# A change to a kernel

A Trainium2 kernel in raw Bass. Each change is traced through the code before it is run; then its result is given, and at the end why.

## The inputs

From the reference program:

~~~python
D_MODEL = 1024
BATCH = 1
SEQ = 512
DEPTH = 2
N_MIXERS = 4
DN_ALPHA = (2.0 * DEPTH) ** 0.25
DN_BETA = (8.0 * DEPTH) ** -0.25
LN_EPS = 1e-5
GDN_HEADS = 8
GDN_DK = D_MODEL // GDN_HEADS
GDN_DV = D_MODEL // GDN_HEADS
GDN_CONV = 4
GDN_CHUNK = 64
RET_HEADS = 4
RET_DK = D_MODEL // RET_HEADS
RET_DV = 2 * D_MODEL // RET_HEADS
RET_CHUNK = 128
RET_ROPE_BASE = 10000.0
GMLP_CHUNK = 128
GMLP_WIDTH = 2 * D_MODEL
GMLP_GROUPS = 8
SB_HEADS = 16
SB_DH = D_MODEL // SB_HEADS
SB_BLOCK = 128
FFN_HIDDEN = ((8 * D_MODEL // 3 + 255) // 256) * 256
FFN_CONV = 3
F32 = jnp.float32
DEPTH_2 = 1
HG_HEADS = 4
HG_HD = 128
HG_WIDTH = HG_HEADS * HG_HD
HG_CHUNK = 64
NSA_HEADS = 8
NSA_KV_HEADS = 2
NSA_HD = 64
NSA_GROUP = NSA_HEADS // NSA_KV_HEADS
NSA_WIDTH = NSA_HEADS * NSA_HD
NSA_KV_WIDTH = NSA_KV_HEADS * NSA_HD
N_BRANCH = 3
CMP_BLOCK = 32
CMP_STRIDE = 16
CMP_HIDDEN = 256
SLC_BLOCK = 64
SLC_TOPK = 16
SLC_Q_CHUNK = 64
WIN = 512
WIN_Q_BLOCK = 128
ROPE_DIM = NSA_HD // 4
def setup_inputs(seed=0):
    out = dict(first_inputs(seed))
    for name, value in second_inputs(seed + 1).items():
        if name != "x":
            out[name + "_2"] = value
    return out
def setup_inputs(seed=0):
    import zlib
    import numpy as np
    out = dict(_drawn_inputs(seed))
    spreads = {}
    factors = {'cond_b': 8.0,
     'ada_b': 4.429,
     'ffn_conv_b': 8.0,
     'gdn_norm_w': 8.0,
     'norm1_g_2': 6.833,
     'hg_norm_g_2': 22.073,
     'q_norm_g_2': 93.804,
     'k_norm_g_2': 30.593,
     'pe_cmp_2': 200.0,
     'norm2_g_2': 20.198,
     'conv_b_2': 20.775}
    for name, (base, spread) in spreads.items():
        noise = np.random.default_rng([zlib.crc32(name.encode()), seed]).standard_normal(out[name].shape)
        drawn = base * np.exp(spread * noise) if base else spread * noise
        out[name] = __import__('jax').numpy.asarray(drawn.astype(out[name].dtype))
    for name, factor in factors.items():
        out[name] = (out[name] * factor).astype(out[name].dtype)
    return out
~~~

## The kernel

This version passes the check below. Parts that the changes do not touch are left out, as marked.

~~~python
from contextlib import ExitStack
import numpy as np
import concourse.bass as bass
from concourse import mybir
ACT = mybir.ActivationFunctionType
ALU = mybir.AluOpType
F32 = mybir.dt.float32
I32 = mybir.dt.int32
AX = mybir.AxisListType.X
P = 128
D = 1024
T = 512
KC = D // P
# ... lines 14 to 23 left out
NH, NG, ND = 8, 2, 64
CB, CS = 32, 16
NCMP = (T - CB) // CS + 1
# ... lines 27 to 33 left out
        self.n, self.plan, self.engine = 0, plan, engine
    def tick(self, *name):
        self.n += 1
        if name:
            self.plan[(self.engine, *name)] = self.n
        return 1
# ... lines 40 to 72 left out
def program(nc, dr, out, plan):
    loads = load_order()
    load_at = {key: n for n, key in enumerate(loads)}
    with ExitStack() as ctx:
# ... lines 77 to 80 left out
        B = [ctx.enter_context(nc.psum_tensor(f"bank{i}", [P, 512], F32)) for i in range(8)]
        B4 = [b[:, :].rearrange("p (i c) -> p i c", c=P) for b in B]
        pe_done, act_done, dve_done, pool_done = (sem(n) for n in ("pe_done", "act_done", "dve_done", "pool_done"))
# ... lines 84 to 93 left out
        PE, AC, DV, PO = (Steps(plan, e) for e in ("pe", "act", "dve", "pool"))
        DONE = {"pe": pe_done, "act": act_done, "dve": dve_done, "pool": pool_done}
        def at(*name):
            return plan.get(name, 1)
# ... lines 98 to 101 left out
        ident = sb("ident", [P, P])
# ... lines 103 to 113 left out
        gvec = sb("gvec", [P, 16])
# ... lines 115 to 120 left out
        def region(offset, *shape):
            size = int(np.prod(shape))
            v = arena[:, offset:offset + size]
            if len(shape) == 2:
                v = v.rearrange("p (a b) -> p a b", b=shape[1])
            if len(shape) == 3:
                v = v.rearrange("p (a b c) -> p a b c", b=shape[1], c=shape[2])
            return v
# ... lines 129 to 195 left out
        before, bias1 = small[:, 56:64], small[:, 48:56]
# ... lines 197 to 232 left out
        def act_first(act):
            act.wait_ge(vectors_in, 16 * N_VECTORS)
            nc.scalar.activation(evec[:, 1, :], cvec[:, 2, :], ACT.Silu).then_inc(act_done, AC.tick())
            for n in range(2):
                act.wait_ge(pe_done, at("pe", "cond", "rows", n))
                nc.scalar.activation(first_rows[n], B[n][:, :], ACT.Copy).then_inc(act_done, AC.tick("cond", "rows", n))
            act.wait_ge(dve_done, at("dve", "condition"))
            wide = before.rearrange("p (k o) -> p k o", o=1).to_broadcast([P, KC, 32])
            nc.scalar.activation(e32, wide, ACT.Silu).then_inc(act_done, AC.tick("e32"))
            nc.scalar.activation(evec[:, 0, :], before, ACT.Silu).then_inc(act_done, AC.tick("conditions"))
            for name, dst in (("wab", wab), ("gvec", gvec), ("sel", sel[0:GH]), ("gconv", gconv), ("ones", ones)):
                load(name, dst, gdn_in)
            for m in range(4):
                act.wait_ge(pe_done, at("pe", "first", "rows", m))
                nc.scalar.activation(first_rows[2 + m], B[4 + m][:, :], ACT.Copy).then_inc(act_done, AC.tick("first", "rows", m))
# ... lines 248 to 289 left out
        def dve_ada(dve, i, l, k0=0, k1=KC):
# ... lines 291 to 305 left out
            for k in range(k0, k1):
                if k == 0:
                    ins = nc.vector.tensor_scalar(acc, w[:, :, 0, :], evec[:, e, 0:1], None, ALU.mult)
                else:
                    dve.wait_ge(dve_done, ada_step[0])
                    ins = nc.vector.scalar_tensor_tensor(out=acc, in0=w[:, :, k, :], scalar=evec[:, e, k:k + 1], in1=acc,
# ... lines 312 to 331 left out
        def gdn_ahead(pe, s0, s1):
            for s in range(s0, min(s1, 7 * AHEAD_OUT)):
                n, k = s // 7, s % 7
                if k == 0:
                    if n >= 2:
                        pe.wait_ge(dve_done, at("dve", "gdn_out", "ahead", n - 2))
# ... lines 338 to 344 left out
                if k == 6:
                    ins.then_inc(pe_done, PE.tick("gdn_out", "ahead", n))
        def dve_ahead(dve, tag, i, n, bank):
            g = mod1 if i < 2 else mod
            dve.wait_ge(pe_done, at("pe", tag, "ahead", n))
            nc.vector.scalar_tensor_tensor(out=XT[:, n, :], in0=B[bank][:, :], scalar=g[:, i, 16 + n:17 + n], in1=XT[:, n, :],
                                           op0=ALU.mult, op1=ALU.add).then_inc(dve_done, DV.tick(tag, "ahead", n))
        def pe_gdn_out(pe):
# ... lines 353 to 355 left out
            for n in (4, 5):
                pe.wait_ge(dve_done, at("dve", tag, "ahead", n - 2))
# ... lines 358 to 540 left out
        def act_down(act, i, has_squares=True):
# ... lines 542 to 548 left out
            for p in range(KC // 2):
# ... lines 550 to 557 left out
                nc.scalar.activation(up_m1[0], B[p % 2][:, 0:TH], ACT.Copy).then_inc(act_done, AC.tick(tag, "m1", p))
                act.wait_ge(pe_done, at("pe", tag, "M7", p))
                nc.scalar.activation(up_m7, B[4 + p % 2][:, 0:TH], ACT.Copy).then_inc(act_done, AC.tick(tag, "m7", p))
# ... lines 561 to 589 left out
        def dve_down(dve, i, gate, mi, has_mean, has_squares=True):
# ... lines 591 to 593 left out
            def add(n, half, src, gated, name=None):
# ... lines 595 to 598 left out
                ins = nc.vector.scalar_tensor_tensor(out=x, in0=src, scalar=g[:, mi, gate + n:gate + n + 1], in1=x, op0=ALU.mult, op1=ALU.add)
# ... lines 600 to 703 left out
        def dve_layer_norm(dve, tag, stats, which, i, sc, sh, scaled):
# ... lines 705 to 724 left out
            for m, part in enumerate(parts):
# ... lines 726 to 730 left out
                nc.vector.tensor_tensor(x, x, wide(rstd, part), ALU.mult).then_inc(dve_done, DV.tick(tag, "normed", c, n0))
# ... lines 732 to 736 left out
        def dve_whole_norm(dve, tag):
# ... lines 738 to 741 left out
            for n in range(KC):
                nc.vector.tensor_tensor(XT[:, n, :], XT[:, n, :], B[2][:, :], ALU.subtract).then_inc(dve_done, DV.tick())
                if n == 3:
                    dve.wait_ge(act_done, at("act", tag, "rstd"))
                    dve.wait_ge(dve_done, DV.n)
                    for m in range(4):
                        nc.vector.tensor_tensor(XT[:, m, :], XT[:, m, :], rstd, ALU.mult).then_inc(dve_done, DV.tick(tag, "normed", m))
                if n > 3:
                    dve.wait_ge(dve_done, DV.n)
                    nc.vector.tensor_tensor(XT[:, n, :], XT[:, n, :], rstd, ALU.mult).then_inc(dve_done, DV.tick(tag, "normed", n))
# ... lines 752 to 754 left out
        def act_rsqrt(act, out_, src, eps):
            nc.scalar.activation(out_, src, ACT.Ln, bias=gvec[:, eps:eps + 1]).then_inc(act_done, AC.tick())
            act.wait_ge(act_done, AC.n)
            return nc.scalar.activation(out_, out_, ACT.Exp, scale=-0.5)
        def act_layer_norm(act, tag, stats, hooks):
# ... lines 760 to 767 left out
            for c, cols in enumerate(HALVES):
                for n in range(KC):
                    act.wait_ge(dve_done, at("dve", tag, "normed", c, n))
# ... lines 771 to 775 left out
        def act_square_norm(act, tag, stats):
# ... lines 777 to 782 left out
            for n in range(KC):
                act.wait_ge(dve_done, at("dve", tag, "normed", n))
# ... lines 785 to 789 left out
        def pool_layer_norm(pool, tag, after="modulated"):
# ... lines 791 to 797 left out
        def act_rms(act, tag, stats, hooks=None):
            begin(None, None, tag)
            if hooks is None:
                act.wait_ge(pe_done, at("pe", stats, "sums", KC - 1))
                act_rsqrt(act, rstd, B[3][:, :], 5).then_inc(act_done, AC.tick(tag, "rstd"))
                for n in range(KC):
                    act.wait_ge(dve_done, at("dve", tag, "normed", n))
                    nc.scalar.activation(HT[:, n, :], HT[:, n, :], ACT.Identity, bias=comb_v[:, 1, n:n + 1])\
                        .then_inc(act_done, AC.tick(tag, "modulated", n))
            else:
# ... lines 808 to 811 left out
                for c, cols in enumerate(HALVES):
                    for n in range(KC):
                        act.wait_ge(dve_done, at("dve", tag, "normed", c, n))
# ... lines 815 to 819 left out
        def dve_rms(dve, tag, which, sc, sh, affine=None):
            begin(None, None, tag)
            dve_combine(dve, which, 2, sc, sh, None)
            if affine is not None:
                dve.wait_ge(act_done, at("act", tag, "rstd"))
                dve.wait_ge(dve_done, DV.n)
                for n in range(KC):
                    dve.wait_ge(pool_done, at("pool", affine, "affine", n))
                    nc.vector.scalar_tensor_tensor(out=HT[:, n, :], in0=XT[:, n, :], scalar=comb_v[:, 0, n:n + 1], in1=rstd,
                                                   op0=ALU.mult, op1=ALU.mult).then_inc(dve_done, DV.tick(tag, "normed", n))
            else:
                dve.wait_ge(dve_done, DV.n)
                for c, cols in enumerate(HALVES):
                    dve.wait_ge(act_done, at("act", tag, "rstd", c))
                    for n in range(KC):
                        nc.vector.scalar_tensor_tensor(out=HT[:, n, cols], in0=XT[:, n, cols], scalar=comb_v[:, 0, n:n + 1], in1=rstd[:, cols],
                                                       op0=ALU.mult, op1=ALU.mult).then_inc(dve_done, DV.tick(tag, "normed", c, n))
# ... lines 837 to 880 left out
        def dve_up(dve, i):
# ... lines 882 to 899 left out
            def taps(j, out_, src, half, name):
                dve.wait_ge(act_done, at("act", tag, name, j))
                for m in range(1, 3):
# ... lines 903 to 906 left out
                    last.then_inc(dve_done, DV.tick(tag, "conv" if half == 0 else "conv_u", j))
# ... lines 908 to 915 left out
            def ada(j, half):
                first_blocks = {1: (0, 0, 2), 2: (0, 2, 5), 3: (0, 5, 8), 7: (1, 0, 4), 8: (1, 4, 8)}
                step = 2 * j + half - 1
# ... lines 919 to 959 left out
        def act_keep_m1(act, i, j):
# ... lines 961 to 964 left out
            nc.scalar.activation(up_kept(j), up_bank(j)[:, 0:TH], ACT.Copy).then_inc(act_done, AC.tick(tag, "m1", j))
# ... lines 966 to 968 left out
        def act_up(act, i):
# ... lines 970 to 982 left out
            def keep_m7(j):
# ... lines 984 to 986 left out
                nc.scalar.activation(up_m7, B[2 + j % 2][:, 0:TH], ACT.Copy).then_inc(act_done, AC.tick(tag, "m7", j))
            for j in range(FC + 1):
# ... lines 989 to 996 left out
                if j:
                    act.wait_ge(dve_done, at("dve", tag, "conv", j - 1))
                    nc.scalar.activation(ffn_y[:, (j - 1) % 2, :], ffn_y[:, (j - 1) % 2, :], ACT.Silu).then_inc(act_done, AC.tick(tag, "gate", j - 1))
# ... lines 1000 to 1041 left out
        def pe_gdn(pe):
# ... lines 1043 to 1099 left out
            def vtok(h):
# ... lines 1101 to 1104 left out
                pe.wait_ge(act_done, at("act", "gdn", "silu", h, 2))
# ... lines 1106 to 1122 left out
            for h in range(GH):
# ... lines 1124 to 1129 left out
                def ahead(n0, n1):
                    if h + 2 < GH:
                        pe_dense4(pe, ("gdn", h + 2), n0, n1)
                    elif h + 1 == GH:
                        gdn_ahead(pe, 24 + n0, 24 + n1)
# ... lines 1135 to 1185 left out
                nc.tensor.matmul(B[5][:, 0:P], G["kd4"][:, 0, :], G["U4"][:, 0, :], start=True, stop=True).then_inc(pe_done, PE.tick("gdn", "kv", h, 0))
# ... lines 1187 to 1190 left out
                for i in range(1, NT):
# ... lines 1192 to 1199 left out
                    if i < NT - 1:
                        nc.tensor.matmul(B[5][:, 0:P], G["kd4"][:, i, :], gdn_vn[:, i % 2, :], start=True, stop=True)\
                            .then_inc(pe_done, PE.tick("gdn", "kv", h, i))
# ... lines 1203 to 1212 left out
        def act_gdn(act):
# ... lines 1214 to 1218 left out
            nc.scalar.activation(S1[0:GH, :], B[3][0:GH, :], ACT.Abs, bias=gvec[0:GH, 2:3]).then_inc(act_done, AC.tick())
            nc.scalar.activation(S2[0:GH, :], B[3][0:GH, :], ACT.Relu, bias=gvec[0:GH, 2:3]).then_inc(act_done, AC.tick())
# ... lines 1221 to 1223 left out
            nc.scalar.activation(small[0:GH, 40:41], gvec[0:GH, 1:2], ACT.Exp).then_inc(act_done, AC.tick())
# ... lines 1225 to 1247 left out
            def silu(h, u):
# ... lines 1249 to 1253 left out
                nc.scalar.activation(G[("qs", "ks", "vs")[u]], G[("cq", "ck", "cv")[u]], ACT.Silu).then_inc(act_done, AC.tick("gdn", "silu", h, u))
            def square(h, u):
                act.wait_ge(act_done, at("act", "gdn", "silu", h, u))
# ... lines 1257 to 1259 left out
            def roots(h):
# ... lines 1261 to 1264 left out
                nc.scalar.activation(G["r2"], B[2][:, :], ACT.Ln, bias=gvec[:, 5:6]).then_inc(act_done, AC.tick())
# ... lines 1266 to 1271 left out
            def gate(h):
# ... lines 1273 to 1275 left out
                nc.scalar.activation(G["zs"], B[1][:, :], ACT.Silu).then_inc(act_done, AC.tick("gdn", "z", h))
            def lower(h):
                act.wait_ge(pe_done, at("pe", "gdn", "LT", h))
                nc.scalar.activation(G["LT"], B[4][:, :], ACT.Copy).then_inc(act_done, AC.tick("gdn", "LT", h))
            def oroot(h):
# ... lines 1281 to 1284 left out
                nc.scalar.activation(G["ro"], B[3][:, :], ACT.Ln, bias=gvec[:, 5:6]).then_inc(act_done, AC.tick("gdn", "oln", h))
# ... lines 1286 to 1299 left out
            for h in range(GH):
# ... lines 1301 to 1318 left out
                nc.scalar.activation(G["U"], B[2][:, :], ACT.Copy).then_inc(act_done, AC.tick("gdn", "U", h))
                act.wait_ge(pe_done, at("pe", "gdn", "W", h))
                nc.scalar.activation(G["W"], B[3][:, :], ACT.Copy).then_inc(act_done, AC.tick("gdn", "W", h))
# ... lines 1322 to 1326 left out
                nc.scalar.activation(OT_g[:, h, :], B[3][:, :], ACT.Copy, scale=gvec[:, 0:1]).then_inc(act_done, AC.tick("gdn", "oc", h))
# ... lines 1328 to 1331 left out
        def dve_conv4(dve, h, u, j0=0, j1=4):
            out_, src = G[("cq", "ck", "cv")[u]], B[u % 2]
            if j0 == 0:
                dve.wait_ge(pe_done, at("pe", "gdn", "proj", h, u))
                if h:
                    dve.wait_ge(act_done, at("act", "gdn", "silu", h - 1, u))
            for j in range(j0, j1):
# ... lines 1339 to 1341 left out
                else:
                    dve.wait_ge(dve_done, conv_step[0])
                    ins = nc.vector.scalar_tensor_tensor(out=out_[:, j:], in0=src[:, 0:T - j], scalar=tap, in1=out_[:, j:],
# ... lines 1345 to 1347 left out
        def dve_gdn(dve):
# ... lines 1349 to 1416 left out
            def normed(h):
                dve.wait_ge(act_done, at("act", "gdn", "ro", h))
                dve.wait_ge(dve_done, at("dve", "gdn", "gated", h))
                nc.vector.tensor_tensor(OT_g[:, h, :], OT_g[:, h, :], G["ro"], ALU.mult).then_inc(dve_done, DV.tick("gdn", "out", h))
# ... lines 1421 to 1428 left out
            for h in range(GH):
# ... lines 1430 to 1481 left out
                for i in range(NT):
# ... lines 1483 to 1488 left out
                    if i < NT - 1:
                        dve.wait_ge(pe_done, at("pe", "gdn", "kv", h, i))
# ... lines 1491 to 1632 left out
        def act_keep_out(act, name, p):
            act.wait_ge(pe_done, at("pe", "ret_out", name, p))
            if name == "M1":
                if p == 0:
                    act.wait_ge(dve_done, at("dve", "ret", "c", "g", RH - 1, 1))
                nc.scalar.activation(out_m1[p], out_banks[p][0][:, 0:TH], ACT.Copy).then_inc(act_done, AC.tick("ret_out", "m1", p))
            else:
                if p >= 2:
                    act.wait_ge(dve_done, at("dve", "ret_out", "bt", p - 2))
                nc.scalar.activation(out_m7[p % 2], out_banks[p][1][:, 0:TH], ACT.Copy).then_inc(act_done, AC.tick("ret_out", "m7", p))
# ... lines 1643 to 1768 left out
        def pe_ret(pe):
# ... lines 1770 to 1788 left out
            def first_products(kind, h):
# ... lines 1790 to 1796 left out
                for a in range(2):
                    if kind == "v" and h:
                        if a == 0:
                            pe.wait_ge(dve_done, at("dve", "ret", "centred", h - 1, 3))
                        else:
                            pe.wait_ge(act_done, at("act", "ret", "std", h - 1))
# ... lines 1803 to 1879 left out
        def dve_ret(dve):
# ... lines 1881 to 1946 left out
            def scaled(h):
                dve.wait_ge(act_done, at("act", "ret", "std", h))
# ... lines 1949 to 2020 left out
            dve.wait_ge(act_done, at("act", "ret", "std", RH - 1))
# ... lines 2022 to 2038 left out
        def act_keep_ret(act, name, kind, h, a, before):
# ... lines 2040 to 2043 left out
            nc.scalar.activation(dst, src, ACT.Copy).then_inc(act_done, AC.tick("ret", name.lower(), kind, h, a))
        def ret_hooks(act):
            return {(0, 5): lambda: act_keep_ret(act, "M1", "qk", 0, 0, None), (0, 7): lambda: act_keep_ret(act, "M1", "qk", 0, 1, None)}
        def act_ret(act):
# ... lines 2048 to 2059 left out
            def root(h):
                act_root_tables()
                act.wait_ge(pe_done, at("pe", "ret", "var", h))
                act_rsqrt(act, R["rs"], B[5 - 4 * (h % 2)][:, :], 5).then_inc(act_done, AC.tick("ret", "std", h))
            keep("M7", "qk", 0, None)
            for h in range(RH):
# ... lines 2066 to 2071 left out
                for a in range(2):
                    act.wait_ge(pe_done, at("pe", "ret", "M2", "v", h, a))
                    nc.scalar.activation(ret_V[:, a, 0:TH], B[Y + a][:, 0:TH], ACT.Copy).then_inc(act_done, AC.tick("ret", "v", h, a))
# ... lines 2075 to 2077 left out
                for u in range(4):
# ... lines 2079 to 2081 left out
                    nc.scalar.activation(ret_G[:, u, :], B[Y + u][:, :], ACT.Silu).then_inc(act_done, AC.tick("ret", "gate", h, u))
                for c in range(4):
                    act.wait_ge(pe_done, at("pe", "ret", "o", h, c))
                    nc.scalar.activation(OT_r[:, 4 * h + c, :], B[X + c][:, :], ACT.Copy).then_inc(act_done, AC.tick("ret", "o", h, c))
# ... lines 2086 to 2102 left out
        NX = region(o, 8, T); o += 8 * T
        HI = region(o, NT, T); o += NT * T
        VSW = region(o, NT, 280); o += NT * 280
        COSF = region(o, T); o += T
        SINF = region(o, T); o += T
# ... lines 2108 to 2167 left out
        def act_mix_front(act, units_out):
# ... lines 2169 to 2171 left out
            nc.scalar.activation(SINF, angle[1], ACT.Sin).then_inc(act_done, AC.tick())
            nc.scalar.activation(COSF, angle[2], ACT.Sin).then_inc(act_done, AC.tick())
# ... lines 2174 to 2184 left out
        def dve_mix_front(dve):
            def step(ins):
                ins.then_inc(dve_done, DV.tick())
                dve.wait_ge(dve_done, DV.n)
# ... lines 2189 to 2222 left out
        def halves(v, l):
# ... lines 2224 to 2227 left out
        def pe_hg(pe):
# ... lines 2229 to 2231 left out
            for h in range(HH):
# ... lines 2233 to 2256 left out
                for i in range(NT):
# ... lines 2258 to 2260 left out
                    if i < NT - 1:
                        if i:
                            pe.wait_ge(dve_done, at("dve", "hg", "S", h, i - 1))
                        nc.tensor.matmul(B[5][:, 0:P], tiles(hgb["KD"])[:, i, :], hv, start=True, stop=True)\
                            .then_inc(pe_done, PE.tick("hg", "kv", h, i))
# ... lines 2266 to 2274 left out
        def dve_hg(dve):
# ... lines 2276 to 2283 left out
            for h in range(HH):
                q, k = QH[:, h, :], KH[:, h, :]
                def diff(h, t):
# ... lines 2287 to 2293 left out
                    if kind == "diag":
                        b8 = b.rearrange("p (n e) -> p n e", e=8)
                        ins = nc.vector.tensor_tensor(d.rearrange("p (n e) -> p n e", e=8), b8, b8[:, :, x:x + 1].to_broadcast([P, T // 8, 8]),
                                                      ALU.subtract)
                    elif kind == "level":
# ... lines 2299 to 2303 left out
                        ins = nc.vector.tensor_tensor(dup, up, ref, ALU.subtract)
                    elif kind == "qe":
                        ins = nc.vector.tensor_copy(d, b)
                    else:
                        b4 = tiles(b)
                        ins = nc.vector.tensor_tensor(tiles(d), b4[:, :, P - 1:P].to_broadcast([P, NT, P]), b4, ALU.subtract)
# ... lines 2310 to 2322 left out
                for t, (kind, x) in enumerate(TASKS):
# ... lines 2324 to 2332 left out
                    if kind == "diag":
                        if t >= 3:
                            dve.wait_ge(pe_done, at("pe", "hg", "task", h, t - 3))
                        ins = nc.vector.scalar_tensor_tensor(out=HP[t % 3], in0=d, scalar=1.0, in1=q, op0=ALU.min, op1=ALU.mult)
                    elif kind == "level":
                        if x > 3:
                            dve.wait_ge(pe_done, at("pe", "hg", "task", h, t - 1))
                        ins = nc.vector.tensor_tensor(halves(hgb["QL"], x)[1], halves(d, x)[1], halves(q, x)[1], ALU.mult)
                    elif kind == "qe":
                        dve.wait_ge(pool_done, at("pool", "hg", "k", h, t - 1))
                        ins = nc.vector.tensor_tensor(hgb["QE"], d, q, ALU.mult)
                    else:
                        ins = nc.vector.tensor_tensor(HP[t % 3], d, k, ALU.mult)
# ... lines 2346 to 2361 left out
                for i in range(NT - 1):
                    dve.wait_ge(pe_done, at("pe", "hg", "kv", h, i))
                    if i == 0:
                        ins = nc.vector.tensor_copy(hgS[:, 0, :], B[5][:, 0:P])
                    else:
                        dve.wait_ge(dve_done, DV.n)
                        ins = nc.vector.scalar_tensor_tensor(out=hgS[:, i % 2, :], in0=hgS[:, (i - 1) % 2, :], scalar=small[:, 16 + i:17 + i],
# ... lines 2369 to 2372 left out
        def pool_hg(pool):
            begin(pool, "pool", "mix")
            pool.wait_ge(dve_done, at("dve", "hg", "zeros"))
            for h in range(HH):
                k = KH[:, h, :]
                for t, (kind, x) in enumerate(TASKS[:12]):
                    pool.wait_ge(dve_done, at("dve", "hg", "q", h, t))
                    if kind == "diag":
                        p8 = HP[t % 3].rearrange("p (n e) -> p n e", e=8)
                        k8 = k.rearrange("p (n e) -> p n e", e=8)
                        ins = nc.gpsimd.tensor_tensor(p8, p8, k8[:, :, x:x + 1].to_broadcast([P, T // 8, 8]), ALU.mult)
                    else:
                        ins = nc.gpsimd.tensor_tensor(halves(hgb["KL"], x)[0], halves(HD[t % 3], x)[0], halves(k, x)[0], ALU.mult)
                    ins.then_inc(pool_done, PO.tick("hg", "k", h, t))
            PO.mark("end", "mix")
        def act_hg(act):
# ... lines 2389 to 2398 left out
            for h in range(HH):
# ... lines 2400 to 2408 left out
                nc.scalar.activation(hgb["KD"], B[3][:, :], ACT.Copy).then_inc(act_done, AC.tick("hg", "kd", h))
# ... lines 2410 to 2416 left out
                act_units(act, units_out, units_done(h, HG_SLOTS - 1))
                act_root_tables()
                act.wait_ge(pe_done, at("pe", "hg", "oss", h))
                act_rsqrt(act, hgb["AT"], B[5][:, :], 5).then_inc(act_done, AC.tick("hg", "ostd", h))
            act.wait_ge(act_done, AC.n)
            nc.scalar.activation(VSW[:, :, 256:280], VSW[:, :, 256:280], ACT.Sigmoid).then_inc(act_done, AC.tick())
            AC.mark("end", "mix")
        sqn = [region(work + m * T, T) for m in range(2)]
        rsn = [region(work + 2 * T, T), region(work + 3 * T, T)]
# ... lines 2426 to 2432 stand in the diff
        Pn = [region(o + m * 2 * T, 2 * NT, P) for m in range(3)]; o += 6 * T
        PTn = [region(o + m * 2 * T, 2, T) for m in range(2)]; o += 4 * T
        tri = region(o, T); o += T
        KCMP = region(o, 32); o += 32
        VCMP = region(o, 2, ND); o += 2 * ND
        assert o <= 26000
        SB = ((0, 1), (6, 7))
        NORMED = [4, 0, 1, 2, 3, 6, 7]
# ... lines 2441 to 2448 stand in the diff
            def ahead(n, k0=0, k1=4):
                if n >= 2 and k0 == 0:
                    pe.wait_ge(dve_done, at("dve", "mix_out", "ahead", n - 2))
                ins = out_steps(pe, "mix_out", n, MIX_BANK[n], lambda c: GH_[:, c, :], k0, k1, k0 == 0, k1 == 4)
                if k1 == 4:
                    ins.then_inc(pe_done, PE.tick("mix_out", "ahead", n))
                    if n == KC - 1:
                        used(("mix_out", 0))
            begin(None, None, "nsa")
            pe.wait_ge(act_done, at("act", "mix", "unit", len(UNITS) - 1))
            pe.wait_ge(dve_done, at("dve", "hg", "out", HH - 2))
            ahead(0, 0, 3)
            ahead(1, 0, 3)
            begin(pe, "pe", "nsa")
            def ss(n):
                pe.wait_ge(act_done, at("act", "nsa", "sq", n))
                nc.tensor.matmul(B[n % 2][:, :], headsum[:, :], sqn[n % 2], start=True, stop=True).then_inc(pe_done, PE.tick("nsa", "ss", n))
            def compress(s0, s1):
                for s in range(s0, min(s1, 2 * CB)):
                    kv, l = 1 - s // CB, s % CB
                    if l == 0:
# ... lines 2470 to 2513 stand in the diff
                    for i in range(NT):
                        for g in range(NG):
                            last = nc.tensor.matmul(B4[SB[n % 2][g]][:, i, 0:NCMP], NX[half(g), r, i * P:(i + 1) * P], KCMP[half(g), 0:NCMP],
                                                    start=True, stop=True)
                else:
                    for g in range(NG):
                        last = nc.tensor.matmul(B[SB[n % 2][g]][:, 0:(i + 1) * P], NX[half(g), r, i * P:(i + 1) * P],
                                                NX[half(g), 5 + b, 0:(i + 1) * P], start=True, stop=True)
                last.then_inc(pe_done, PE.tick("nsa", "score", n))
            def values(n):
                r, b, i = ITEMS[n]
                pe.wait_ge(act_done, at("act", "nsa", "pt", n, 1))
                if b == 0:
                    if r:
                        pe.wait_ge(dve_done, at("dve", "nsa", "o", r - 1))
                    for g in range(NG):
                        last = nc.tensor.matmul(B[4 + g][half(g), :], VCMP[0:NCMP, g, :], PTn[n % 2][0:NCMP, g, :], start=True, stop=True)
                else:
                    for j in range(i + 1):
                        for g in range(NG):
                            last = nc.tensor.matmul(B[4 + g][half(g), i * P:(i + 1) * P], VSW[:, j, (b - 1) * P + g * ND:(b - 1) * P + (g + 1) * ND],
                                                    PTn[n % 2][:, g, j * P:(j + 1) * P], start=False, stop=True, skip_group_check=True)
# ... lines 2536 to 2546 stand in the diff
                        if b == 0:
                            last = nc.tensor.transpose(B4[2 + g][0:NCMP, j, :], Pn[n % 3][:, 4 * g + j, 0:NCMP], ident[:, :])
                        else:
                            last = nc.tensor.transpose(B4[2 + g][:, j, :], Pn[n % 3][:, 4 * g + j, :], ident[:, :])
                    last.then_inc(pe_done, PE.tick("nsa", "pt", n, g))
                if n:
                    values(n - 1)
            values(len(ITEMS) - 1)
            PE.mark("end", "nsa")
        def act_nsa(act):
            begin(act, "act", "nsa")
            act_root_tables()
            for n, c in enumerate(NORMED):
                if n >= 2:
                    act.wait_ge(pe_done, at("pe", "nsa", "ss", n - 2))
                nc.scalar.activation(sqn[n % 2], NX[:, c, :], ACT.Square).then_inc(act_done, AC.tick("nsa", "sq", n))
                act.wait_ge(pe_done, at("pe", "nsa", "ss", n))
                if n >= 2:
                    act.wait_ge(dve_done, at("dve", "nsa", "normed", n - 2))
# ... lines 2566 to 2577 stand in the diff
                if n >= 3:
                    act.wait_ge(pe_done, at("pe", "nsa", "pt", n - 3, 1))
                if b == 0:
                    for g in range(NG):
                        act.wait_ge(dve_done, at("dve", "nsa", "max", n, g))
                        nc.scalar.activation(Pn[n % 3][:, 4 * g:4 * g + 4, 0:NCMP], B4[SB[n % 2][g]][:, :, 0:NCMP], ACT.Exp, scale=SCALE)\
                            .then_inc(act_done, AC.tick("nsa", "exp", n, g))
                else:
                    for g in range(NG):
# ... lines 2587 to 2592 left out
            for n, (r, b, i) in enumerate(ITEMS):
# ... lines 2594 to 2597 left out
                for g in range(NG):
                    act.wait_ge(pe_done, at("pe", "nsa", "pt", n, g))
                    if b == 0:
                        ins = nc.scalar.activation(PTn[n % 2][0:NCMP, g, :], B[2 + g][0:NCMP, :], ACT.Copy)
                    else:
                        ins = nc.scalar.activation(PTn[n % 2][:, g, 0:(i + 1) * P], B[2 + g][:, 0:(i + 1) * P], ACT.Copy)
                    ins.then_inc(act_done, AC.tick("nsa", "pt", n, g))
            AC.mark("end", "nsa")
        def dve_nsa(dve):
            begin(dve, "dve", "nsa")
            def step(ins):
                ins.then_inc(dve_done, DV.tick())
                dve.wait_ge(dve_done, DV.n)
            def blocks_of(kv):
                for g in range(NG):
                    for a in range(2):
                        tok = NX[half(g), 4 + kv, a * CS:a * CS + NCMP * CS].rearrange("p (n l) -> p l n", l=CS)
                        dst = XP[half(g), kv, a * CS:(a + 1) * CS, g * NCMP:(g + 1) * NCMP]
                        pos = pecmp[half(g), kv, a * CS:(a + 1) * CS].rearrange("p (l o) -> p l o", o=1).to_broadcast([ND, CS, NCMP])
                        ins = nc.vector.tensor_tensor(dst, tok, pos, ALU.add)
                ins.then_inc(dve_done, DV.tick("nsa", "blocks", kv))
            blocks_of(1)
            nc.vector.memset(tri[:, 0:3 * P], 0.0).then_inc(dve_done, DV.tick())
# ... lines 2621 to 2640 stand in the diff
                r, b, i = ITEMS[n]
                dve.wait_ge(pe_done, at("pe", "nsa", "score", n))
                if b == 0:
                    S = [B4[SB[n % 2][g]][:, :, 0:NCMP] for g in range(NG)]
                    m4 = [small[:, 24 + 4 * g:28 + 4 * g] for g in range(NG)]
                    for g in range(NG):
                        ins = nc.vector.tensor_tensor(S[g], S[g], cm, ALU.add)
                    step(ins)
                    for g in range(NG):
                        ins = nc.vector.reduce_max(m4[g], S[g], AX)
                    step(ins)
                    for g in range(NG):
                        nc.vector.tensor_tensor(S[g], S[g], m4[g].rearrange("p (i o) -> p i o", o=1).to_broadcast([P, NT, NCMP]), ALU.subtract)\
                            .then_inc(dve_done, DV.tick("nsa", "max", n, g))
                else:
                    for g in range(NG):
                        S, c = B[SB[n % 2][g]], 2 * (n % 2) + g
# ... lines 2658 to 2664 stand in the diff
                dve.wait_ge(act_done, at("act", "nsa", "exp", n, 1))
                if b == 0:
                    Pc = Pn[n % 3][:, :, 0:NCMP]
                    s8 = small[:, 32:40]
                    step(nc.vector.reduce_sum(s8, Pc, AX))
                    step(nc.vector.reciprocal(s8, s8))
                    for g in range(NG):
                        s4 = s8[:, 4 * g:4 * g + 4]
                        step(nc.vector.tensor_tensor(s4, s4, valid, ALU.mult))
                        step(nc.vector.tensor_tensor(s4, s4, VSW[:, :, 256 + 3 * (NG * 2 * g + r)], ALU.mult))
                        w4 = s4.rearrange("p (i o) -> p i o", o=1).to_broadcast([P, NT, NCMP])
                        nc.vector.tensor_tensor(Pc[:, 4 * g:4 * g + 4, :], Pc[:, 4 * g:4 * g + 4, :], w4, ALU.mult)\
                            .then_inc(dve_done, DV.tick("nsa", "p", n, g))
                else:
                    c = 40 + 2 * (n % 2)
                    step(nc.vector.reciprocal(small[:, c:c + 2], small[:, c:c + 2]))
# ... lines 2681 to 2689 left out
        def pool_nsa(pool):
            begin(pool, "pool", "nsa")
            for g in range(NG):
                other = (1 - g) * NCMP
                ins = nc.gpsimd.memset(XP[half(g), :, :, other:other + NCMP], 0.0)
            ins.then_inc(pool_done, PO.tick("nsa", "zeros"))
            PO.mark("end", "nsa")
        def dve_o(dve, r):
            last_item = max(n for n, item in enumerate(ITEMS) if item[0] == r)
            dve.wait_ge(pe_done, at("pe", "nsa", "pv", last_item))
            nc.vector.tensor_copy(HT[half(0), 4 + r, :], B[4][half(0), :])
            nc.vector.tensor_copy(HT[half(1), 4 + r, :], B[5][half(1), :]).then_inc(dve_done, DV.tick("nsa", "o", r))
        comb = sb("comb", [P, P + 8])
        headsum = sb("headsum", [P, P])
        rot = sb("rot", [P, P])
        w2c = sb("w2c", [P, 2, 2, ND])
# ... lines 2706 to 2708 left out
        def load(name, dst, landed):
            nc.scalar.dma_start(dst[tuple([slice(None)] * len(dst.shape))], dr[name]).then_inc(landed, 16)
# ... lines 2711 to 2866 left out
    last = np.arange(NCMP) * CS + CB - 1
# ... lines 2868 to 2908 left out
    for half in range(2):
# ... lines 2910 to 2957 left out
    nsa = w[512:].reshape(NG, 4, ND, D).transpose(1, 0, 2, 3).reshape(512, D)
# ... lines 2959 to 2977 left out
~~~

## The check

Each version is built for the chip and then run in the instruction-level simulator with its race detector on. The run must end, and the outputs must be finite and agree with the reference within bounds. A version can fail by a data race, a semaphore race, a deadlock, NaN or inf, wrong values, a read of memory that it has not written, or a refusal by the build. The simulator fills memory that was never written with NaN and refuses most reads of bytes that still belong to an earlier tile.

## Change 1, to the kernel above

~~~diff
--- before.py
+++ after.py
@@ -2426,7 +2426,7 @@
         tan = region(work + 4 * T, T)
         XP = region(0, 2, CB, 2 * NCMP)
         o = 4 * CB * NCMP
-        SIL = region(o, 2, 256); o += 512
+        SIL = region(o, 4, 256); o += 1024
         HID = region(o, 4, 2 * NCMP); o += 8 * NCMP
         assert o <= 4 * HH * T
         o = work
@@ -2441,8 +2441,9 @@
         GAIN = {0: 0, 1: 0, 2: 0, 3: 0, 4: 1, 6: 2, 7: 3}
         SCALE = ND ** -0.5
         ITEMS = [(r, b, i) for r in range(4) for b, i in [(0, 0)] + [(b, i) for b in (1, 2) for i in range(NT)]]
-        MIX_BANK = [6, 7, 6, 7, 6, 7, 6, 7]
-        MIX_AHEAD = {0: 2, 1: 3, 3: 4, 4: 5, 5: 6}
+        MIX_BANK = [6, 7, 6, 7, 6, 7, 6, 3]
+        MIX_AHEAD = {0: 2, 1: 3, 2: 4, 3: 5, 4: 6}
+        CMP_ROWS = (slice(0, 2 * NCMP), slice(ND, ND + 2 * NCMP))
         def half(g):
             return slice(ND * g, ND * g + ND)
         def pe_nsa(pe):
@@ -2470,44 +2471,50 @@
                         pe.wait_ge(dve_done, at("dve", "nsa", "blocks", kv))
                         pe.wait_ge(pool_done, at("pool", "nsa", "zeros"))
                     w = slot_of(pe, ("cmp", kv, l // 16)).rearrange("p (l n) -> p l n", n=256)
-                    last = nc.tensor.matmul(B[4 + kv][0:2 * NCMP, 0:256], XP[:, kv, l, :], w[:, l % 16, :], start=(l == 0), stop=(l == CB - 1))
+                    last = nc.tensor.matmul(B[4 + kv][CMP_ROWS[l % 2], 0:256], XP[:, kv, l, :], w[:, l % 16, :], start=(l < 2), stop=(l >= CB - 2))
                     if l % 16 == 15:
                         last.then_inc(pe_done, PE.tick("nsa", "cmp1", kv, l // 16))
                         used(("cmp", kv, l // 16))
             ss(0)
             ahead(0, 3, 4)
             ahead(1, 3, 4)
-            for n, c in enumerate(NORMED):
-                if n + 1 < len(NORMED):
-                    ss(n + 1)
-                compress(10 * n, 10 * n + 5)
+            def rotate(n):
+                pe.wait_ge(dve_done, at("dve", "nsa", "normed", n))
+                nc.tensor.matmul(B[2 + n % 2][:, :], rot[:, :], NX[:, NORMED[n], :], start=True, stop=True).then_inc(pe_done, PE.tick("nsa", "rot", n))
+            LAST = len(NORMED) - 1
+            for n in range(LAST):
+                ss(n + 1)
+                compress(12 * n, 12 * n + 6)
                 if n in MIX_AHEAD:
                     ahead(MIX_AHEAD[n])
-                pe.wait_ge(dve_done, at("dve", "nsa", "normed", n))
-                nc.tensor.matmul(B[2 + n % 2][:, :], rot[:, :], NX[:, c, :], start=True, stop=True).then_inc(pe_done, PE.tick("nsa", "rot", n))
-                compress(10 * n + 5, 10 * n + 10)
+                rotate(n)
+                compress(12 * n + 6, 12 * n + 12)
             for kv in (1, 0):
-                pe.wait_ge(act_done, at("act", "nsa", "silu", kv))
+                pe.wait_ge(act_done, at("act", "nsa", "halves", kv))
+                if kv:
+                    pe.wait_ge(dve_done, at("dve", "mix_out", "ahead", KC - 2))
                 for hc in range(2):
-                    last = nc.tensor.transpose(B[6][:, (2 * kv + hc) * 2 * NCMP:(2 * kv + hc + 1) * 2 * NCMP],
-                                               SIL[0:2 * NCMP, kv, hc * P:(hc + 1) * P], ident[0:2 * NCMP, 0:2 * NCMP])
+                    for m in range(2):
+                        last = nc.tensor.matmul(B[6][:, (2 * kv + hc) * 2 * NCMP:(2 * kv + hc + 1) * 2 * NCMP],
+                                                SIL[CMP_ROWS[0], 2 * kv + m, hc * P:(hc + 1) * P], ident[CMP_ROWS[0], CMP_ROWS[0]],
+                                                start=(m == 0), stop=(m == 1))
             last.then_inc(pe_done, PE.tick("nsa", "hidT"))
-            ahead(7)
+            pe.wait_ge(dve_done, at("dve", "nsa", "rotated", LAST - 1))
+            ahead(KC - 1, 0, 2)
             pe.wait_ge(act_done, at("act", "nsa", "hid"))
-            pe.wait_ge(dve_done, at("dve", "nsa", "rotated", len(NORMED) - 1))
             for g in range(NG):
                 blk = slice(g * NCMP, (g + 1) * NCMP)
                 for hc in range(2):
-                    nc.tensor.matmul(B[2][half(g), 0:NCMP], w2c[:, 0, hc, :], HID[:, hc, blk], start=(hc == 0), stop=(hc == 1))
+                    nc.tensor.matmul(B[4][half(g), 0:NCMP], w2c[:, 0, hc, :], HID[:, hc, blk], start=(hc == 0), stop=(hc == 1))
                 for hc in range(2):
-                    last = nc.tensor.matmul(B[3][0:NCMP, g * ND:(g + 1) * ND], HID[:, 2 + hc, blk], w2c[:, 1, hc, :],
+                    last = nc.tensor.matmul(B[5][0:NCMP, g * ND:(g + 1) * ND], HID[:, 2 + hc, blk], w2c[:, 1, hc, :],
                                             start=(hc == 0), stop=(hc == 1))
             last.then_inc(pe_done, PE.tick("nsa", "cmp2"))
-            pe.wait_ge(act_done, at("act", "nsa", "cmp2"))
+            rotate(LAST)
             def scores(n):
                 r, b, i = ITEMS[n]
-                if n == 1:
-                    pe.wait_ge(dve_done, at("dve", "mix_out", "ahead", KC - 1))
+                if n == 0:
+                    pe.wait_ge(act_done, at("act", "nsa", "cmp2"))
                 if n >= 2:
                     pe.wait_ge(act_done, at("act", "nsa", "exp", n - 2, 1))
                 if b == 0:
@@ -2536,11 +2543,15 @@
                 last.then_inc(pe_done, PE.tick("nsa", "pv", n))
             scores(0)
             scores(1)
+            ahead(KC - 1, 2, 4)
             for n, (r, b, i) in enumerate(ITEMS):
                 if n + 2 < len(ITEMS):
                     scores(n + 2)
                 for g in range(NG):
                     pe.wait_ge(dve_done, at("dve", "nsa", "p", n, g))
+                    if n == 0:
+                        pe.wait_ge(dve_done, at("dve", "nsa", "rotated", LAST))
+                        pe.wait_ge(dve_done, at("dve", "mix_out", "ahead", KC - 1))
                     if n:
                         pe.wait_ge(act_done, at("act", "nsa", "pt", n - 1, g))
                     for j in range(NT if b == 0 else i + 1):
@@ -2566,12 +2577,14 @@
                 act_rsqrt(act, rsn[n % 2], B[n % 2][:, :], 5).then_inc(act_done, AC.tick("nsa", "std", n))
             for kv in (1, 0):
                 act.wait_ge(pe_done, at("pe", "nsa", "cmp1", kv, 1))
-                nc.scalar.activation(SIL[0:2 * NCMP, kv, :], B[4 + kv][0:2 * NCMP, 0:256], ACT.Silu).then_inc(act_done, AC.tick("nsa", "silu", kv))
+                for m, rows_ in enumerate(CMP_ROWS):
+                    ins = nc.scalar.activation(SIL[CMP_ROWS[0], 2 * kv + m, :], B[4 + kv][rows_, 0:256], ACT.Copy)
+                ins.then_inc(act_done, AC.tick("nsa", "halves", kv))
             act.wait_ge(pe_done, at("pe", "nsa", "hidT"))
-            nc.scalar.activation(HID[:, :, :], B[6][:, 0:8 * NCMP].rearrange("p (a n) -> p a n", a=4), ACT.Copy).then_inc(act_done, AC.tick("nsa", "hid"))
+            nc.scalar.activation(HID[:, :, :], B[6][:, 0:8 * NCMP].rearrange("p (a n) -> p a n", a=4), ACT.Silu).then_inc(act_done, AC.tick("nsa", "hid"))
             act.wait_ge(pe_done, at("pe", "nsa", "cmp2"))
-            nc.scalar.activation(KCMP[:, 0:NCMP], B[2][:, 0:NCMP], ACT.Copy).then_inc(act_done, AC.tick())
-            nc.scalar.activation(VCMP[0:NCMP, :, :], B[3][0:NCMP, 0:2 * ND].rearrange("p (g d) -> p g d", g=2), ACT.Copy)\
+            nc.scalar.activation(KCMP[:, 0:NCMP], B[4][:, 0:NCMP], ACT.Copy).then_inc(act_done, AC.tick())
+            nc.scalar.activation(VCMP[0:NCMP, :, :], B[5][0:NCMP, 0:2 * ND].rearrange("p (g d) -> p g d", g=2), ACT.Copy)\
                 .then_inc(act_done, AC.tick("nsa", "cmp2"))
             def exp(n):
                 r, b, i = ITEMS[n]
@@ -2621,20 +2634,6 @@
             nc.vector.tensor_copy(tri[:, 3 * P:4 * P], causal[:, 2, :]).then_inc(dve_done, DV.tick())
             dve_ahead(dve, "mix_out", 2, 0, MIX_BANK[0])
             dve_ahead(dve, "mix_out", 2, 1, MIX_BANK[1])
-            for n, c in enumerate(NORMED):
-                dve.wait_ge(act_done, at("act", "nsa", "std", n))
-                nc.vector.scalar_tensor_tensor(out=NX[:, c, :], in0=NX[:, c, :], scalar=gvec[:, 8 + GAIN[c]:9 + GAIN[c]], in1=rsn[n % 2],
-                                               op0=ALU.mult, op1=ALU.mult).then_inc(dve_done, DV.tick("nsa", "normed", n))
-                dve.wait_ge(pe_done, at("pe", "nsa", "rot", n))
-                nc.vector.tensor_tensor(tan, B[2 + n % 2][:, :], SINF, ALU.mult).then_inc(dve_done, DV.tick())
-                step(nc.vector.tensor_tensor(NX[:, c, :], NX[:, c, :], COSF, ALU.mult))
-                nc.vector.tensor_tensor(NX[:, c, :], NX[:, c, :], tan, ALU.add).then_inc(dve_done, DV.tick("nsa", "rotated", n))
-                dve.wait_ge(dve_done, DV.n)
-                if c == 4:
-                    blocks_of(0)
-                if n in MIX_AHEAD:
-                    dve_ahead(dve, "mix_out", 2, MIX_AHEAD[n], MIX_BANK[MIX_AHEAD[n]])
-            dve_ahead(dve, "mix_out", 2, 7, MIX_BANK[7])
             cm = cmask[:, :, 0:NCMP]
             valid = cmask[:, :, 31:32].rearrange("p i o -> p (i o)")
             def front(n):
@@ -2658,7 +2657,29 @@
                         nc.vector.tensor_tensor_reduce(out=S[:, 0:(i + 1) * P], in0=S[:, 0:(i + 1) * P], in1=tri[:, (3 - i) * P:4 * P],
                                                        scale=-SCALE, scalar=3e38, op0=ALU.add, op1=ALU.min,
                                                        accum_out=small[:, 20 + c:21 + c]).then_inc(dve_done, DV.tick("nsa", "max", n, g))
+            def normed(n):
+                c = NORMED[n]
+                dve.wait_ge(act_done, at("act", "nsa", "std", n))
+                nc.vector.scalar_tensor_tensor(out=NX[:, c, :], in0=NX[:, c, :], scalar=gvec[:, 8 + GAIN[c]:9 + GAIN[c]], in1=rsn[n % 2],
+                                               op0=ALU.mult, op1=ALU.mult).then_inc(dve_done, DV.tick("nsa", "normed", n))
+            def rotated(n):
+                c = NORMED[n]
+                dve.wait_ge(pe_done, at("pe", "nsa", "rot", n))
+                nc.vector.tensor_tensor(tan, B[2 + n % 2][:, :], SINF, ALU.mult).then_inc(dve_done, DV.tick())
+                step(nc.vector.tensor_tensor(NX[:, c, :], NX[:, c, :], COSF, ALU.mult))
+                nc.vector.tensor_tensor(NX[:, c, :], NX[:, c, :], tan, ALU.add).then_inc(dve_done, DV.tick("nsa", "rotated", n))
+                dve.wait_ge(dve_done, DV.n)
+            for n in range(len(NORMED) - 1):
+                normed(n)
+                rotated(n)
+                if n == 0:
+                    blocks_of(0)
+                if n in MIX_AHEAD:
+                    dve_ahead(dve, "mix_out", 2, MIX_AHEAD[n], MIX_BANK[MIX_AHEAD[n]])
+            normed(len(NORMED) - 1)
+            rotated(len(NORMED) - 1)
             front(0)
+            dve_ahead(dve, "mix_out", 2, KC - 1, MIX_BANK[KC - 1])
             for n, (r, b, i) in enumerate(ITEMS):
                 if n + 1 < len(ITEMS):
                     front(n + 1)
~~~

### Trace

1. Hunks in order.
 - SIL grows from (2, 256) to (4, 256), moving HID.
 - MIX_BANK[7] goes from bank 7 to 3; MIX_AHEAD becomes {0:2, 1:3, 2:4, 3:5, 4:6}; CMP_ROWS is new.
 - PE: compress alternates two row ranges of B[4+kv]; `rotate` is a function; the stride becomes 12; transposes become accumulated matmuls in B[6]; cmp2 moves to B[4]/B[5]; ahead(7) is split around scores(0) and scores(1); two waits are added before item 0's transposes.
 - ACT: two Copies per kv ("halves"), Silu into HID, and KCMP/VCMP from B[4]/B[5].
 - DVE: the norm/rotate loop is split and moved below `front`; the ahead 7 add moves after front(0).

2. Space. NCMP = (512-32)/16+1 = 31. XP is 2·32·62 = 3968 and o = 4·32·31 = 3968. SIL covers 3968..4992 and HID 4992..5240. The assertion bound is 4·4·512 = 8192, so it holds. Does the growth reach GH_, which ahead(7) still reads? GH_'s definition is left out. XP, SIL and HID all stay under 6144, and the old SIL/HID (3968..4728) already lay in the 4096..6144 block while GH_ was live. No printed line puts GH_ there.

3. Compress. CMP_ROWS = (0:62, 64:126). l=0 writes rows 0..61 with start, l=1 writes rows 64..125 with start, l=2 adds to the first and l=31 ends the second. Does the start at l=1 erase the group of l=0? The Trainium skill's PSUM page gives the zero region as one bank times the 32-partition quadrants written: quadrants 0-1 against 2-3. They are disjoint, so both partial sums survive. Output start 64 with M=62 is a 64-wide column tile, legal. Whether a group check objects to two open groups in separate quadrants of one bank is not shown by any printed line.

4. Trips: s = 12n..12n+11 for n=0..5 covers 0..71, cut at 64. n=0 does s 0..11 (kv 1); n=2 does 24..29, then 30..35, where s=32 begins kv 0 and waits `blocks, 0`. DVE produces blocks 0 after rotated(0), whose rotate(0) is earlier on PE. n=5 does 60..63. All 64 steps occur. cmp1 (kv,1) rides l=31, after l=30; matmuls complete in program order, so both halves are final.

5. Halves. ACT reads B[4+kv][0:62] and [64:126], writing SIL[0:62, 2kv+m]. Input starts 0 and 64 and output start 0 are quadrant starts. The increment is on the second Copy; ScalarE is strict FIFO, and the planned tick is that instruction. Slots: kv=1 gives 2,3; kv=0 gives 0,1. PE reads `2 * kv + m`, the same slots, after "halves".

6. Summation. lhsT SIL[0:62, slot, 128 columns] and rhs ident[0:62, 0:62] give [128, 62]; m=0 starts and m=1 adds. The result is the transpose of the sum. Silu then acts on the full sum, in HID. Had Silu stayed on the halves, values would be wrong; it was changed to Copy. Later starts in B[6] clear bits only, and finished column groups keep data. HID indices 0,1 (kv 0) and 2,3 (kv 1) match cmp2's reads.

7. Bank 6. MIX_BANK: 0→6, 2→6, 4→6, 6→6. Is ahead 6 consumed before the matmuls? `if kv:` is taken at kv=1, the first trip, and waits dve ahead 6. DVE issues that at n=4 after PE's ahead(6), so no cycle. scores(1) rewrites banks 6 and 7: hid's read precedes ACT "cmp2", awaited in scores(0). Bank 7 last held ahead 5, and ahead(7, 0, 2) waits dve ahead 5 (k0 == 0, n-2 = 5). The dropped scores(1) wait is thus covered.

8. MIX_AHEAD order: ahead(2) at n=0 waits add 0; ahead(3) waits add 1; ahead(4) at n=2 waits add 2 (DVE n=0); ahead(5) waits add 3 (DVE n=1); ahead(6) waits add 4 (DVE n=2). Each is earlier than what DVE needs from PE next. Adds 0 and 1 precede the DVE loop.

9. Banks 2 and 3. rotate(n) writes B[2+n%2] after normed(n), which follows rotated(n-1) on DVE, so the reader of n-2 is done. ahead(7, 0, 2) writes bank 3, last used by rotate(5); PE first waits `rotated, LAST - 1` = 5. Does anything write bank 3 before ahead(7, 2, 4) finishes the sum? cmp2 uses 4/5, rotate(6) uses 2, scores(0) uses 0/1 and scores(1) uses 6/7. Nothing does. Item 0's transposes write 2 and 3 after waits on rotated(6) and add 7.

10. Banks 4 and 5. cmp2 overwrites compress results after PE has waited both "halves". KCMP reads B[4][:, 0:31], where g=0,1 wrote rows 0..63 and 64..127: complete. VCMP reads B[5][0:31, 0:128]: complete. values(0), in trip n=1, rewrites both banks after the "cmp2" wait in scores(0).

11. NX reads. scores(0) needs NX[0] and KCMP; chunk 0 is n=1, covered by rotated(5). scores(1) reads NX[6], which is n=5, covered. NX[7] (n=6) is first needed by scores(5), issued in trip n=3, after trip 0's rotated(LAST) wait. Banks 0/1: ss(6) and ss(5) are read by ACT std before "cmp2", so scores(0) is safe.

12. Deadlock around the last rotation. DVE rotated(6) waits PE rotate(6), which follows the hid wait and cmp2. hid needs hidT, which needs halves; ACT reaches halves after std(6), needing ss(6) (PE n=5) and normed(4). No link needs rotated(6) back. DVE front(0) waits scores(0), and add 7 waits ahead(7, 2, 4), which follows scores(1) with no DVE wait between. Closed. `used(("mix_out", 0))` comes later; the load schedule is left out, but no printed slot read lies between the old place and the new.

13. Work-region overlaps. Pn[0] covers sqn, Pn[1] rsn, Pn[2] tan plus T more. exp(0) waits max 0, after rotated(6) on DVE, and ss(6) was waited by ACT. exp(1) waits front(1), after add 7. Only Pn[0] and KCMP/VCMP can now be written while GH_ is still read; Pn[0] covers just sqn, already written with GH_ live. KCMP at work+11T against GH_ cannot be tested from printed lines; it adjoins tri, also written early.

14. Names: normed/rotated are defined before their calls; step, tan and S come from the enclosing scopes. blocks_of(0) under n == 0 equals c == 4, since NORMED[0] = 4.

15. Weighing. No printed line gives a fault. The riskiest access is the split ahead(7) in bank 3, closed by the rotated(LAST-1) wait before it and the two waits at item 0. The residual doubt is the interleaved groups in one bank and the unseen place of GH_. The forecast is a pass.

Verdict before the run: it passes the check (chance of passing: 83 in 100).

### Result

The version passed the check. It also gave the right result on a Trainium2 chip.

## Why change 1 passed

A near version failed with a data race:

~~~text
PsumBankConflict: PSUM bank conflict (core 0): PE WRITE(bank6) and the earlier PE WRITE(bank6) both use PSUM bank 6, partitions 0-31, and nothing orders them: the earlier instruction is PE instruction #4754 and engine PE is only synchronized with PE instructions through #4748. PSUM collision: two Tensor Engine matmuls from different row tiles (stationary operands at SBUF partitions 0 and 64, tiling mode 64x128) write the same PSUM bank quadrant (partitions 0-127 and 0-127) without ordering. The PE array runs different row tiles of one tiling mode concurrently; on trn2 this is NRT error 1004 (PSUM_COLLISION) at 4 or more fp32 columns per matmul and silently wrong sums at 1-2 columns.
[cut]
~~~

From that version to this one:

~~~diff
--- before.py
+++ after.py
@@ -2427,5 +2427,5 @@
         XP = region(0, 2, CB, 2 * NCMP)
         o = 4 * CB * NCMP
-        SIL = region(o, 2, 256); o += 512
+        SIL = region(o, 4, 256); o += 1024
         HID = region(o, 4, 2 * NCMP); o += 8 * NCMP
         assert o <= 4 * HH * T
@@ -2495,7 +2495,8 @@
                     pe.wait_ge(dve_done, at("dve", "mix_out", "ahead", KC - 2))
                 for hc in range(2):
-                    for m, rows_ in enumerate(CMP_ROWS):
-                        last = nc.tensor.matmul(B[6][:, (2 * kv + hc) * 2 * NCMP:(2 * kv + hc + 1) * 2 * NCMP], SIL[rows_, kv, hc * P:(hc + 1) * P],
-                                                ident[rows_, rows_], start=(m == 0), stop=(m == 1))
+                    for m in range(2):
+                        last = nc.tensor.matmul(B[6][:, (2 * kv + hc) * 2 * NCMP:(2 * kv + hc + 1) * 2 * NCMP],
+                                                SIL[CMP_ROWS[0], 2 * kv + m, hc * P:(hc + 1) * P], ident[CMP_ROWS[0], CMP_ROWS[0]],
+                                                start=(m == 0), stop=(m == 1))
             last.then_inc(pe_done, PE.tick("nsa", "hidT"))
             pe.wait_ge(dve_done, at("dve", "nsa", "rotated", LAST - 1))
@@ -2577,6 +2578,6 @@
             for kv in (1, 0):
                 act.wait_ge(pe_done, at("pe", "nsa", "cmp1", kv, 1))
-                for rows_ in CMP_ROWS:
-                    ins = nc.scalar.activation(SIL[rows_, kv, :], B[4 + kv][rows_, 0:256], ACT.Copy)
+                for m, rows_ in enumerate(CMP_ROWS):
+                    ins = nc.scalar.activation(SIL[CMP_ROWS[0], 2 * kv + m, :], B[4 + kv][rows_, 0:256], ACT.Copy)
                 ins.then_inc(act_done, AC.tick("nsa", "halves", kv))
             act.wait_ge(pe_done, at("pe", "nsa", "hidT"))
~~~

The place most exposed to a break is the pair of accumulating matmuls that transpose and sum the two compress halves in bank 6. In the near version they took `SIL[rows_, kv, ...]` with `ident[rows_, rows_]`. For m=0 the stationary operand starts at partition 0, for m=1 at partition 64, and both write B[6] on partitions 0-127. With no wait between them, these are two row tiles of mode 64x128 in one bank quadrant.

The message names exactly that: stationary operands at partitions 0 and 64, bank 6, PE #4754, with PE synchronized only through #4748. The rule is in the message and in the Trainium skill's PSUM page: different row tiles may not write one bank at the same time, and software must order them.

This version has ACT place both halves on partitions 0..61, in slots `2 * kv + m`. PE reads `SIL[CMP_ROWS[0], 2 * kv + m, ...]` and `ident[CMP_ROWS[0], CMP_ROWS[0]]`, so both matmuls use the same row tile. SIL's four slots exist for this.

Compress also writes bank 4+kv at rows 0 and 64, but those are column tiles on disjoint partitions, fed by all partitions of XP. The PSUM page allows this.

The trace in hindsight. Step 6 quotes the deciding operands, `SIL[0:62, slot, 128 columns]` and ident[0:62, 0:62], but does not check their row tile. No step names the row-tile hazard, and step 15 calls the split ahead(7) in bank 3 "the riskiest access". Step 3 does close the compress writes, by quadrants.

Step 14 is false in "step, tan and S come from the enclosing scopes": `S` is assigned inside `front`, and `normed` and `rotated` do not use it. Step 2 is also loose where it puts the old SIL/HID (3968..4728) in the 4096..6144 block: SIL begins at 3968, which is 128 elements below that block.

Steps 2 and 13 rest on the left-out place of GH_, step 12 on the left-out load schedule, and step 3 left the group check open. The pass settles those for the build and simulator; the chip run gave the right result too.

To carry over. When a transpose or sum is split into matmuls that accumulate in one PSUM bank, check the start partition of each stationary operand: starts at 0 and 64 with K of 64 or less are different row tiles, and in one tiling mode, writing the same bank quadrant, they need an ordering between them.
